# A change to a kernel

A Trainium2 kernel in raw Bass. Each change is traced through the code before it is run; then its result is given, and at the end why.

## The inputs

From the reference program:

~~~python
D_MODEL = 1024
BATCH = 1
SEQ = 512
DEPTH = 1
N_META = 16
RET_HEADS = 4
RET_QK_HEAD = 128
RET_V_HEAD = 256
RET_CHUNK = 128
ROPE_BASE = 10000.0
HY_WIDTH = D_MODEL
HY_SHORT_CONV = 3
HY_EMB_DIM = 33
HY_FILTER_ORDER = 64
HY_FAST_DECAY_PCT = 0.3
HY_SLOW_DECAY_PCT = 1.5
HY_DECAY_TARGET = 1e-2
N_EXPERTS = 16
EC_CAPACITY = 2
D_FF_EXPERT = 2 * D_MODEL
RMS_EPS = 1e-6
RET_QK_W = RET_HEADS * RET_QK_HEAD
RET_V_W = RET_HEADS * RET_V_HEAD
IN_SPLITS = (RET_QK_W, RET_QK_W, RET_V_W, RET_V_W, 3 * HY_WIDTH, D_MODEL, D_MODEL)
IN_PROJ_W = sum(IN_SPLITS)
kernel_name = 'hybrid_retention_hyena_ecmoe_encoder'
_drawn_inputs = setup_inputs
def setup_inputs(seed: int = 0) -> dict:
    key = jax.random.key(seed)
    ks = iter(jax.random.split(key, 40))
    f32 = jnp.float32
    L = DEPTH
    def nrm(shape, scale):
        return jax.random.normal(next(ks), shape, f32) * scale
    hh = jnp.arange(RET_HEADS, dtype=f32)
    decay_base = jnp.log(2.0 ** (5.0 + hh) - 1.0)
    return {
        'x': nrm((BATCH, SEQ, D_MODEL), 1.0),
        'meta_tokens': nrm((N_META, D_MODEL), 1.0),
        'norm1_g': 1.0 + nrm((L, D_MODEL), 0.01),
        'w_in': nrm((L, D_MODEL, IN_PROJ_W), D_MODEL ** -0.5),
        'ret_decay_fwd': decay_base[None] + nrm((L, RET_HEADS), 0.1),
        'ret_decay_bwd': decay_base[None] + nrm((L, RET_HEADS), 0.1),
        'ret_head_norm_g': 1.0 + nrm((L, RET_V_W), 0.01),
        'w_ret_out': nrm((L, RET_V_W, D_MODEL), RET_V_W ** -0.5),
        'hy_conv_w': nrm((L, HY_SHORT_CONV, 3 * HY_WIDTH), HY_SHORT_CONV ** -0.5),
        'hy_conv_b': nrm((L, 3 * HY_WIDTH), 0.01),
        'hy_filt_w1': nrm((L, HY_EMB_DIM, HY_FILTER_ORDER), HY_EMB_DIM ** -0.5),
        'hy_filt_b1': nrm((L, HY_FILTER_ORDER), 0.01),
        'hy_filt_w2': nrm((L, HY_FILTER_ORDER, HY_FILTER_ORDER), HY_FILTER_ORDER ** -0.5),
        'hy_filt_b2': nrm((L, HY_FILTER_ORDER), 0.01),
        'hy_filt_w3': nrm((L, HY_FILTER_ORDER, HY_FILTER_ORDER), HY_FILTER_ORDER ** -0.5),
        'hy_filt_b3': nrm((L, HY_FILTER_ORDER), 0.01),
        'hy_filt_freq': 1.0 + nrm((L, HY_FILTER_ORDER), 0.01),
        'hy_filt_w4': nrm((L, HY_FILTER_ORDER, 2 * HY_WIDTH), 0.1 * HY_FILTER_ORDER ** -0.5),
        'hy_skip': nrm((L, HY_WIDTH), 1.0),
        'w_hy_out': nrm((L, HY_WIDTH, D_MODEL), HY_WIDTH ** -0.5),
        'w_o': nrm((L, D_MODEL, D_MODEL), D_MODEL ** -0.5),
        'norm2_g': 1.0 + nrm((L, D_MODEL), 0.01),
        'w_router': nrm((L, D_MODEL, N_EXPERTS), D_MODEL ** -0.5),
        'w_exp_gate': nrm((L, N_EXPERTS, D_MODEL, D_FF_EXPERT), D_MODEL ** -0.5),
        'w_exp_up': nrm((L, N_EXPERTS, D_MODEL, D_FF_EXPERT), D_MODEL ** -0.5),
        'w_exp_down': nrm((L, N_EXPERTS, D_FF_EXPERT, D_MODEL), D_FF_EXPERT ** -0.5),
        'final_norm_g': 1.0 + nrm((D_MODEL,), 0.01),
    }
def setup_inputs(seed=0):
    import zlib
    import numpy as np
    out = dict(_drawn_inputs(seed))
    spreads = {}
    factors = {'norm1_g': 4.359,
     'ret_head_norm_g': 64.0,
     'hy_conv_b': 5.168,
     'hy_filt_b1': 8.0,
     'hy_filt_b2': 8.0,
     'hy_filt_b3': 8.0,
     'hy_filt_freq': 8.0,
     'norm2_g': 40.832,
     'final_norm_g': 31.413}
    for name, (base, spread) in spreads.items():
        noise = np.random.default_rng([zlib.crc32(name.encode()), seed]).standard_normal(out[name].shape)
        drawn = base * np.exp(spread * noise) if base else spread * noise
        out[name] = __import__('jax').numpy.asarray(drawn.astype(out[name].dtype))
    for name, factor in factors.items():
        out[name] = (out[name] * factor).astype(out[name].dtype)
    return out
~~~

## The kernel

This version passes the check below. Parts that the changes do not touch are left out, as marked.

~~~python
from contextlib import ExitStack
import concourse.bass as bass
from concourse import mybir
F32 = mybir.dt.float32
F16 = mybir.dt.float16
BF16 = mybir.dt.bfloat16
U32 = mybir.dt.uint32
ALU = mybir.AluOpType
ACT = mybir.ActivationFunctionType
AX_X = mybir.AxisListType.X
D, SEQ, NMETA, HEADS, DK, DV = 1024, 512, 16, 4, 128, 256
T = SEQ + NMETA
E, FF = 16, 2048
CAP = 2 * T // E
ROUNDS = -(-CAP // 8)
EPS = 1e-6
# ... lines 17 to 22 stand in the diff
HALF = 512
UW = TS[-1][0] + T
U0 = TS[-1][0]
W_S = 2.0 ** 8
Z_S = 2.0 ** -2
F_S = 2.0 ** 6
G_S = 2.0 ** -8
# ... lines 30 to 40 left out
F_W1, F_W2, F_W3, F_B, F_FQ, N_FP = 0, 64, 128, 192, 195, 196
def chunk_list():
    out = []
    for hf in range(2):
        for part in (1, 2, 0):
# ... lines 46 to 58 left out
MOE_CH = 12
RING = 4
# ... lines 61 to 66 stand in the diff
        jobs.append((name, sem, count))
    u = 0
# ... lines 69 to 71 left out
    for hf in range(2):
        for part in range(3):
            for i in range(4):
                u += 1
# ... lines 76 to 89 stand in the diff
                    add(("Y", hf, i), "y_done", hf * 4 + i + 1)
    for i in range(8):
# ... lines 92 to 124 left out
JOBS = job_list()
AT = {name: n for n, (name, _, _) in enumerate(JOBS)}
NJ = len(JOBS)
LAST_JOB = []
for _n in range(NCH):
# ... lines 130 to 139 left out
    elif _n < C_O:
        _g = "GA" if _n < C_B else "GB"
        _c, _o = divmod(_n - (C_A if _n < C_B else C_B), 2)
        LAST_JOB.append(AT[(("YA" if _n < C_B else "YB") if _o else _g, 2 * _c + 1)])
    else:
        LAST_JOB.append(AT[("WO", _n - C_O, NT - 1)])
# ... lines 146 to 153 stand in the diff
        "idx_found cols_in x_in xe_done chain w_hi w_lo xcur_hi xcur_lo "
        "chunk_used psum_free hidt_hi hidt_lo ye_ready rows_landed "
        "fin_sq fin_root fin_inv fin_ready").split()
def build(nc, A, out, xn2_rows, h_rows):
    ctx = ExitStack()
    with ctx:
        base = (nc.sbuf_base + 63) // 64 * 64
        SM, XN, YA, YB = 0, 4096, 4096 + 21120, 4096 + 2 * 21120
        RAW = YB + 16896
        SPL = RAW + 24576
        TOP = SPL + 24576
# ... lines 165 to 167 left out
        def sb(name, shape, dt, off):
            return nc.alloc_sbuf_tensor_at(name, shape, dt, offset=base + off)
        S = {n: ctx.enter_context(nc.semaphore("s_" + n)) for n in SEMS}
# ... lines 171 to 173 left out
        ps_all = ctx.enter_context(nc.psum_tensor("ps_all", [128, 4096], F32))
        par = sb("par", [128, N_PAR], F32, SM)
        con = sb("con", [128, N_CON], F32, SM + 1024)
        ident = sb("ident", [128, 128], F32, SM + 1056)
# ... lines 178 to 190 left out
        gate = sb("gate", [CAP, E], F32, SM + 3904)
# ... lines 192 to 201 stand in the diff
        hid = sb("hid", [128, 16 * CAP], F32, XN + 10560)
        ye = sb("ye", [CAP, D], F32, XN + 14784)
        xg = sb("xg", [CAP, D], F32, YA)
        hidt_end = sb("hidt_end", [128, 2, 16 * CAP], F16, YA + 4096)
# ... lines 206 to 213 left out
        g2b = sb("g2b", [128, D], F32, SLATE)
        junk2 = sb("junk2", [128, D], F32, SLATE + 4096)
        xn2t = sb("xn2t", [128, KD, T], F32, SLATE + 8192)
        work = sb("work", [E, T], F32, SLATE + 8192 + 16896)
# ... lines 218 to 236 stand in the diff
        rot = [sb(f"rot{i}", [128, T], F32, TOP + 8512 + 2112 * i) for i in range(2)]
        sqb = sb("sqb", [128, 2, T], F32, TOP + 12736)
        rs = sb("rs", [128, HEADS, T], F32, TOP)
# ... lines 240 to 251 left out
        def pair(n, a=0, b=1024, p=128):
            q = n % 4
            return ps_all[0:p, 1024 * q + a:1024 * q + b]
        def full(n, p0=0, p1=128):
            q = n % 4
            return ps_all[p0:p1, 1024 * q + P0:1024 * q + P0 + T]
# ... lines 258 to 277 left out
        def _(sp):
            sp.dma_start(htok[0:NMETA, 0, :], A["meta_tokens"]).then_inc(S["h_tok"], 16)
            sp.dma_start(htok[:, 1:NT, :], A["x"][0].rearrange("(k p) d -> p k d", p=128)).then_inc(S["h_tok"], 16)
            def load_chunk(n):
                if n >= 3:
                    sp.wait_ge(S["raw_lo"], n - 2)
                name, c0 = CHUNKS[n]
                sp.dma_start(raw[n % 3][:, :, :], w[name][:, :, c0:c0 + CW]).then_inc(raw_in[n % 3], 16)
            def load_first(c):
                src = gate_src(0, c) if c < 4 else up_src(0, c - 4)
                sp.dma_start(slot_dst(c, 2), src).then_inc(slot_in[c % SLOTS], 16)
            for n in range(NCH):
                load_chunk(n)
# ... lines 291 to 298 stand in the diff
                if n == 12:
                    sp.wait_ge(S["tile_done"], AT[("Z", 1, NT - 1)] + 1)
                    sp.dma_start(cosT[:, :], A["c_cos"]).then_inc(S["tables"], 16)
                    sp.dma_start(sinT[:, :], A["c_sin"]).then_inc(S["tables"], 16)
                    sp.dma_start(utab[:, :], A["c_u"]).then_inc(S["tables"], 16)
                if n >= C_A + 1 and n < C_A + 5:
                    if n == C_A + 1:
                        sp.wait_ge(S["yain_split"], KD)
                    load_first(n - C_A - 1)
                if n == C_B + 2:
                    sp.wait_ge(S["tile_done"], AT[("YA", KD - 1)] + 1)
                    sp.dma_start(h[0:NMETA, 0, :], A["meta_tokens"]).then_inc(S["h_again"], 16)
                    sp.dma_start(h[:, 1:NT, :], A["x"][0].rearrange("(k p) d -> p k d", p=128)).then_inc(S["h_again"], 16)
            sp.wait_ge(S["tile_done"], AT[("YB", KD - 1)] + 1)
            sp.dma_start(g2b[:, :], A["norm2_g"][0].partition_broadcast(128)).then_inc(S["g2_row"], 16)
            sp.wait_ge(S["tile_done"], AT[("WO", 3, NT - 1)] + 1)
# ... lines 315 to 333 left out
            sp.wait_ge(S["rows_landed"], 32 + 16 * E)
            for k in range(1, NT):
                sp.dma_start(hfin[:, k - 1, :], h_rows[TS[k][0]:TS[k][0] + 128, :]).then_inc(h_back[k - 1], 16)
            for k in range(1, NT):
                sp.wait_ge(S["fin_ready"], k)
                sp.dma_start(out[0, 128 * (k - 1):128 * k, :], hfin[:, k - 1, :]).then_inc(S["out_stored"], 16)
            sp.wait_ge(S["out_stored"], 16 * (NT - 1))
        @block.gpsimd
# ... lines 342 to 375 stand in the diff
            pool.wait_ge(S["h_add"], 4 * NT)
# ... lines 377 to 403 left out
        def _(act):
# ... lines 405 to 414 left out
                    act.wait_ge(S["tile_done"], LAST_JOB[n - 3] + 1)
# ... lines 416 to 431 left out
            def u_evac(u):
                hf, r = divmod(u, 12)
                part, i = divmod(r, 4)
                j = AT[("U", hf, (1, 2, 0).index((1, 2, 0)[part]), i)]
                ct = (8, 16, 0)[part] + 4 * hf + i
                act.wait_ge(S["tile_done"], j + 1)
# ... lines 438 to 442 left out
            for j in range(KD):
                act.wait_ge(S["tile_done"], AT[("X", j)] + 1)
                nc.scalar.activation(xnt[:, j, 0, :], full(AT[("X", j)]), ACT.Copy,
                                     scale=par[:, C_G1 + j:C_G1 + j + 1]).then_inc(S["x_hi"], 1)
# ... lines 447 to 450 left out
            for hf in range(2):
                for part in range(3):
                    for c in range(2):
# ... lines 454 to 486 stand in the diff
            nc.scalar.activation(dec[:, 8:16], dec[:, 0:8], ACT.Ln, bias=ones[:, 0:1]).then_inc(S["dec_ln"], 1)
# ... lines 488 to 496 left out
                    act.wait_ge(S["tile_done"], j + 1)
# ... lines 498 to 501 left out
                    act.wait_ge(S["tile_done"], j + 1)
                    if hh:
                        act.wait_ge(S["tile_done"], AT[("N", hh - 1)] + 1)
# ... lines 505 to 507 left out
                act.wait_ge(S["tile_done"], j + 1)
# ... lines 509 to 512 left out
                    act.wait_ge(S["tile_done"], AT[("GR", j)] + 1)
# ... lines 514 to 521 left out
                    act.wait_ge(S["tile_done"], AT[("GA", j)] + 1)
# ... lines 523 to 529 left out
                    act.wait_ge(S["tile_done"], AT[("GB", j)] + 1)
# ... lines 531 to 546 left out
                    act.wait_ge(S["tile_done"], AT[("YB", KD - 1)] + 1)
# ... lines 548 to 551 left out
                act.wait_ge(S["tile_done"], AT[("XT", j)] + 1)
# ... lines 553 to 580 left out
            act.wait_ge(S["tile_done"], AT[("WO", 3, NT - 1)] + 1)
# ... lines 582 to 621 left out
        def _(dve):
            chain = [0]
            def link(ins):
                chain[0] += 1
                ins.then_inc(S["chain"], 1)
                dve.wait_ge(S["chain"], chain[0])
# ... lines 628 to 646 left out
                dve.wait_ge(S["tile_done"], j + 1)
# ... lines 648 to 668 left out
            def conv(u):
                hf, r = divmod(u, 12)
                part, i = divmod(r, 4)
# ... lines 672 to 676 left out
                if part == 0:
                    nc.vector.scalar_tensor_tensor(zt_c[:, i, :], up[:, 2:T + 2], w2, ac[:, :], ALU.mult, ALU.add).then_inc(S["u_used"], 1)
                    return
                link(nc.vector.scalar_tensor_tensor(ac[:, :], up[:, 2:T + 2], w2, ac[:, :], ALU.mult, ALU.add))
                if part == 1:
                    dve.wait_ge(S["u_used"], 12 * hf + i + 1)
                    nc.vector.tensor_tensor(zt_c[:, i, :], zt_c[:, i, :], ac[:, :], ALU.mult).then_inc(S["u_used"], 1)
                else:
                    n = 4 * hf + i
                    dve.wait_ge(S["y_done"], n + 1)
# ... lines 687 to 743 stand in the diff
            dve.wait_ge(S["tile_done"], AT[("Y", 1, 3)] + 1)
# ... lines 745 to 754 left out
                dve.wait_ge(S["tile_done"], j + 1)
# ... lines 756 to 780 left out
                    dve.wait_ge(S["tile_done"], j + 1)
# ... lines 782 to 800 left out
                    dve.wait_ge(S["tile_done"], AT[("YA", j)] + 1)
                    dve.wait_ge(S["gate_ready"], j + 1)
                    nc.vector.scalar_tensor_tensor(mix32[:, j, :], full(AT[("YA", j)]), MIX_S / (W_S * YA_S), sgt[j % 2][:, :],
                                                   ALU.mult, ALU.mult).then_inc(S["mix_a"], 1)
# ... lines 805 to 808 left out
                    dve.wait_ge(S["tile_done"], AT[("YB", j)] + 1)
# ... lines 810 to 812 left out
                    nc.vector.scalar_tensor_tensor(tb[j % 2][:, :], full(AT[("YB", j)]), MIX_S / (W_S * YB_S), sgt[j % 2][:, :],
                                                   ALU.mult, ALU.mult).then_inc(S["mix_b"], 1)
# ... lines 815 to 826 left out
                    dve.wait_ge(S["tile_done"], j + 1)
# ... lines 828 to 837 left out
            dve.wait_ge(S["tile_done"], j + 1)
# ... lines 839 to 850 left out
            dve.wait_ge(S["tile_done"], j + 1)
# ... lines 852 to 862 left out
            dve.wait_ge(S["tile_done"], j + 1)
# ... lines 864 to 913 left out
        def _(pe):
            def begin(name):
                n = AT[name]
                if n >= 4:
                    _, sem, count = JOBS[n - 4]
                    pe.wait_ge(S[sem], count)
                return n
            def end(ins):
                ins.then_inc(S["tile_done"], 1)
            def wide(n, p, terms, before=lambda i: None):
                for i, (l, r) in enumerate(terms):
                    before(i)
                    for a, b, c in ((0, CUT, P0), (CUT, T, 512)):
                        last = nc.tensor.matmul(pair(n, c, c + b - a, p), l, r[:, a:b],
                                                start=i == 0, stop=i == len(terms) - 1)
                return last
            def three(l, r):
                return [(l[0], r[0]), (l[0], r[1]), (l[1], r[0])]
# ... lines 932 to 937 left out
            def tokens(n, c, k, src):
                s0, p = TS[k]
                ws = wsp[c % 3]
                i = 0
                for kk in range(KD):
                    for l, r in three([src[:, kk, q, s0:s0 + p] for q in range(2)], [ws[:, q, kk, :] for q in range(2)]):
                        last = nc.tensor.matmul(pair(n, 0, CW, p), l, r, start=i == 0, stop=i == 3 * KD - 1)
# ... lines 945 to 961 left out
            for j in range(KD):
                n = begin(("X", j))
                pe.wait_ge(S["hs_ready"], NT)
                for k, (s0, p) in enumerate(TS):
                    c = P0 + s0
                    last = nc.tensor.transpose(pair(n, c, c + p), htok[0:p, k, 128 * j:128 * j + 128], ident[0:p, 0:p])
# ... lines 968 to 970 left out
            for hf in range(2):
                for part in range(3):
                    for i in range(4):
                        c = 6 * hf + 2 * part + i // 2
                        chunk(c)
                        n = begin(("U", hf, part, i))
# ... lines 977 to 1032 stand in the diff
                end(project(n, C_Q + i // 2, i % 2, xnt))
            for c in range(4):
# ... lines 1035 to 1131 left out
            def down(q, src, at):
                i = q % RING
                for s in range(4):
                    t = 4 * q + s
                    l = [src[:, p, CAP * t:CAP * t + CAP] for p in range(2)]
                    for n in range(2):
# ... lines 1138 to 1141 left out
                        last = nc.tensor.matmul(dst, l[1], wh[i][:, f:f + 512], start=False, stop=t == 15)
# ... lines 1143 to 1178 left out
                down(q, hidt_end, 1536)
# ... lines 1180 to 1198 stand in the diff
    deltas = np.abs(np.linspace(min_decay, max_decay, D)).astype(f32)
    wnd = (np.exp(-(tn[:, None] * deltas[None, :]).astype(np.float64)) * F_S).astype(f32)
# ... lines 1201 to 1207 stand in the diff
    cos, sin = np.cos(ra) / W_S, np.sin(ra) / W_S
    con = np.zeros((128, N_CON), f32)
    for k, (s0, p) in enumerate(TS):
# ... lines 1211 to 1218 stand in the diff
        "c_u": (np.arange(UW)[None, :] - U0 - np.arange(128)[:, None]).astype(f32),
# ... lines 1220 to 1242 left out
    arrays.update(p_par=p_par, p_filt=p_filt)
# ... lines 1244 to 1255 left out
~~~

## The check

Each version is built for the chip and then run in the instruction-level simulator with its race detector on. The run must end, and the outputs must be finite and agree with the reference within bounds. A version can fail by a data race, a semaphore race, a deadlock, NaN or inf, wrong values, a read of memory that it has not written, or a refusal by the build. The simulator fills memory that was never written with NaN and refuses most reads of bytes that still belong to an earlier tile.

## Change 1, to the kernel above

~~~diff
--- before.py
+++ after.py
@@ -17,6 +17,11 @@
 KD = D // 128
 TS = [(0, NMETA)] + [(NMETA + 128 * i, 128) for i in range(SEQ // 128)]
 NT = len(TS)
+HT = T // 2
+KT = HT // 3
+NK = T // KT
+FS = [(0, 128), (128, 128), (256, 16), (272, 128), (400, 128)]
+GF = 272
 CUT = TS[3][0]
 P0 = 512 - CUT
 CW = 256
@@ -61,6 +66,7 @@
 SLOTS = 6
 BANKS = 3
 TIL = 6
+FL_AT = ((0, 1), (2, 3), (4, 5), ())
 def job_list():
     jobs = []
     def add(name, sem, count):
@@ -76,14 +82,15 @@
                 add(("U", hf, part, i), "u_evac", 2 * u)
                 if hf == 0 and part == 0 and i in (1, 3):
                     add(("H", (i + 1) // 2), "filt_arg", 1 + (i + 1) // 2)
-            if part == 0:
-                for k in range(NT):
-                    add(("FL", hf, k), "filt_win", hf * NT + k + 1)
+                if part == 1:
+                    for k in FL_AT[i]:
+                        add(("FL", hf, k), "filt_win", 2 * (hf * NK + k) + 2)
             if part == 1:
-                for f in range(NT):
-                    add(("G", hf, f), "g_evac", hf * NT + f + 1)
-                for k in range(NT):
-                    add(("ZT", hf, k), "zt_split", hf * NT + k + 1)
+                for g in range(4):
+                    add(("G", hf, g), "g_fold", hf * 4 + g + 1)
+                add(("GM", hf), "g_mid", hf + 1)
+                for k in range(3):
+                    add(("ZT", hf, k), "zt_split", hf * 3 + k + 1)
                 for f in range(NT):
                     add(("Z", hf, f), "z_mul", hf * NT + f + 1)
                 for i in range(4):
@@ -146,8 +153,8 @@
 SEMS = ("consts filt_params dft_fwd dft_inv win tables rows2 h_tok h_again g2_row gf_row out_stored "
         "rms1_sq rms1_root rms1_inv hs_ready x_hi x_split border conv_w "
         "raw_hi raw_lo tile_done filt_arg filt_red sin_ready "
-        "u_evac u_step u_used filt_win filt_sum filt_hi filt_lo g_evac z_ready zt_hi zt_split "
-        "z_skip z_mul p_sum p_hi p_lo y_done yb_prod yb_hi yb_split "
+        "u_evac u_step u_used w4_ready filt_win filt_hi filt_lo g_odd g_fold g_mid z_fold zt_hi zt_split "
+        "z_skip z_mul p_sub p_sum p_hi p_lo y_done yb_prod yb_hi yb_split "
         "dec_exp dec_ln dec_neg mask_arg mask_ready rot_mul rot_a rot_ready v_evac sc_ready sq_ready rms_root rms_inv "
         "silu_ready og_ready yain_prod yain_hi yain_split gate_ready mix_a mix_b mix_sum mix_hi mix_split h_add "
         "rms2_sq rms2_root rms2_inv xn2_ready xn2_saved xt_evac lg_zero logits_in lg_sub lg_exp lg_aff work_in "
@@ -192,10 +199,12 @@
         tok = sb("tok", [CAP, E], U32, SM + 3968)
         xnt = sb("xnt", [128, KD, 2, T], F16, XN)
         xn2 = sb("xn2", [128, NT, D], F32, XN)
-        dft_f = sb("dft_f", [128, NT, 4, T], F16, YA)
+        dft_g = sb("dft_g", [128, NK, 4, GF], F16, YA)
+        dft_z = [sb("dft_zc", [128, 3, 2, T], F16, YA + 13056), sb("dft_zs", [128, 3, 2, T], F16, TOP + 82880)]
         yain = sb("yain", [128, KD, 2, T], F16, YA)
         h = sb("h", [128, NT, D], F32, YA)
         ybin = sb("ybin", [128, KD, 2, T], F16, YB)
+        zeo = sb("zeo", [128, 2, 4, HT], F32, YB + 8448)
         xcur = sb("xcur", [128, KD, 2, CAP], F16, XN)
         hidt = sb("hidt", [128, 2, 16 * CAP], F16, XN + 2112)
         sg = sb("sg", [128, 16 * CAP], F32, XN + 6336)
@@ -218,19 +227,20 @@
         upad = [sb(f"upad{i}", [128, T + 2], F32, TOP + 2144 * i) for i in range(2)]
         acc = [sb(f"acc{i}", [128, T], F32, TOP + 4288 + 2112 * i) for i in range(2)]
         zt_c = sb("zt_c", [128, 4, T], F32, TOP + 8512)
-        fp_ = sb("filt_sum_parts", [128, NT, 2, HALF], F16, TOP + 16960)
-        fm_ = sb("filt_dif_parts", [128, NT, 2, HALF], F16, TOP + 27200)
-        zt_t = sb("zt_t", [128, NT, 2, HALF], F16, TOP + 16960)
+        fp_ = sb("filt_sum_parts", [128, NK, 2, HALF], F16, TOP + 16960)
+        fm_ = sb("filt_dif_parts", [128, NK, 2, HALF], F16, TOP + 29248)
+        zt_t = sb("zt_t", [128, 3, 2, 2, HALF], F16, TOP + 16960)
         htok = sb("htok", [128, NT, D], F32, TOP + 16960)
-        gsp = sb("gsp", [128, NT, 2, HALF], F32, TOP + 37440)
-        psp = sb("psp", [128, NT, 4, HALF], F16, TOP + 37440)
-        win = sb("win_t", [128, NT, HALF], F32, TOP + 37440)
-        feat = sb("feat", [33, T], F32, TOP + 37440 + 10240)
-        fpar = sb("fpar", [64, N_FP], F32, TOP + 37440 + 12352)
-        hdn = sb("hdn", [64, T], F32, TOP + 57920)
-        w4 = sb("w4", [64, 2 * D], F32, TOP + 60032)
-        dft_i = sb("dft_i", [128, NT, 4, T], F16, TOP + 68224)
+        gsp = sb("gsp", [128, NT, 2, HALF], F32, TOP + 41536)
+        psp = sb("psp", [128, NT, 4, HALF], F16, TOP + 41536)
+        win = sb("win_t", [128, NK, HALF], F32, TOP + 41536)
+        feat = sb("feat", [33, T], F32, TOP + 53824)
+        fpar = sb("fpar", [64, N_FP], F32, TOP + 55936)
+        hdn = sb("hdn", [64, T], F32, TOP + 62016)
+        w4 = sb("w4", [64, 2 * D], F32, TOP + 64128)
+        dft_y = sb("dft_y", [128, NT, 4, HT], F16, TOP + 72320)
         tmp = [sb(f"tmp{i}", [128, HALF], F32, TOP + 89344 + 2048 * i) for i in range(4)]
+        tmz = tmp + [sb(f"tmz{i}", [128, HALF], F32, TOP + 29248 + 2048 * i) for i in range(4)]
         farg = sb("farg", [64, T], F32, TOP + 89344)
         frnd = sb("frnd", [64, T], F32, TOP + 89344 + 2112)
         junk = sb("junk", [128, D], F32, TOP + 89344 + 4224 - 4224)
@@ -291,8 +301,10 @@
                 if n == 1:
                     sp.dma_start(w4[:, :], A["hy_filt_w4"][0]).then_inc(S["filt_params"], 16)
                     sp.dma_start(win[:, :, :], A["c_win"][:, :, 0, :]).then_inc(S["win"], 16)
-                    sp.dma_start(dft_f[:, :, :, :], A["c_dft_f"]).then_inc(S["dft_fwd"], 16)
-                    sp.dma_start(dft_i[:, :, :, :], A["c_dft_i"]).then_inc(S["dft_inv"], 16)
+                    sp.dma_start(dft_g[:, :, :, :], A["c_dft_g"]).then_inc(S["dft_fwd"], 16)
+                    for a in range(2):
+                        sp.dma_start(dft_z[a][:, :, :, :], A["c_dft_z"][a]).then_inc(S["dft_fwd"], 16)
+                    sp.dma_start(dft_y[:, :, :, :], A["c_dft_y"]).then_inc(S["dft_inv"], 16)
                 if n == 7:
                     sp.wait_ge(S["tile_done"], AT[("Y", 0, 3)] + 1)
                     sp.dma_start(win[:, :, :], A["c_win"][:, :, 1, :]).then_inc(S["win"], 16)
@@ -342,34 +354,32 @@
         def _(pool):
             nc.gpsimd.memset(ones[:, :], 1.0).then_inc(S["border"], 1)
             for hf in range(2):
-                for k in range(NT):
-                    p = TS[k][1]
-                    n = hf * NT + k
-                    pool.wait_ge(S["filt_win"], n + 1)
-                    if n:
-                        pool.wait_ge(S["filt_lo"], 2 * n)
-                        pool.wait_ge(S["filt_hi"], 2 * n)
-                    nc.gpsimd.tensor_tensor(tmp[2][0:p, :], tmp[0][0:p, :], tmp[1][0:p, :], ALU.add).then_inc(S["filt_sum"], 1)
-                    nc.gpsimd.tensor_tensor(tmp[3][0:p, :], tmp[0][0:p, :], tmp[1][0:p, :], ALU.subtract).then_inc(S["filt_sum"], 1)
+                for k in range(NK):
                     for i, dst in enumerate((fp_, fm_)):
-                        pool.wait_ge(S["filt_hi"], 2 * n + i + 1)
-                        pool.wait_ge(S["filt_sum"], 2 * n + i + 1)
-                        nc.gpsimd.tensor_tensor(dst[0:p, k, 1, :], tmp[2 + i][0:p, :], dst[0:p, k, 0, :], ALU.subtract).then_inc(S["filt_lo"], 1)
+                        n = 2 * (hf * NK + k) + i
+                        pool.wait_ge(S["filt_hi"], n + 1)
+                        nc.gpsimd.tensor_tensor(dst[0:KT, k, 1, :], tmp[2 * (k % 2) + i][0:KT, :], dst[0:KT, k, 0, :],
+                                                ALU.subtract).then_inc(S["filt_lo"], 1)
                 pool.wait_ge(S["consts"], 48)
-                pool.wait_ge(S["tile_done"], AT[("ZT", hf, NT - 1)] + 1)
                 for i in range(4):
                     c = C_SK + 4 * hf + i
+                    pool.wait_ge(S["u_used"], 12 * hf + 4 + i + 1)
+                    if hf:
+                        pool.wait_ge(S["tile_done"], AT[("ZT", 0, 2)] + 1)
+                    nc.gpsimd.tensor_tensor(zeo[:, 0, i, :], zt_c[:, i, HT:T], zt_c[:, i, HT - 1::-1], ALU.add).then_inc(S["z_fold"], 1)
+                    nc.gpsimd.tensor_tensor(zeo[:, 1, i, :], zt_c[:, i, HT:T], zt_c[:, i, HT - 1::-1], ALU.subtract).then_inc(S["z_fold"], 1)
+                    pool.wait_ge(S["z_fold"], 8 * hf + 2 * i + 2)
                     nc.gpsimd.tensor_scalar(zt_c[:, i, :], zt_c[:, i, :], par[:, c:c + 1], None, ALU.mult).then_inc(S["z_skip"], 1)
                 for f in range(NT):
-                    p = TS[f][1]
+                    p = FS[f][1]
                     n = hf * NT + f
+                    tz = tmz[4 * (f % 2):4 * (f % 2) + 4]
                     pool.wait_ge(S["z_mul"], n + 1)
-                    nc.gpsimd.tensor_tensor(tmp[0][0:p, :], tmp[0][0:p, :], tmp[1][0:p, :], ALU.subtract).then_inc(S["p_sum"], 1)
-                    nc.gpsimd.tensor_tensor(tmp[2][0:p, :], tmp[2][0:p, :], tmp[3][0:p, :], ALU.add).then_inc(S["p_sum"], 1)
-                    for i in range(2):
-                        pool.wait_ge(S["p_hi"], 2 * n + i + 1)
-                        pool.wait_ge(S["p_sum"], 2 * n + i + 1)
-                        nc.gpsimd.tensor_tensor(psp[0:p, f, 2 * i + 1, :], tmp[2 * i][0:p, :], psp[0:p, f, 2 * i, :], ALU.subtract).then_inc(S["p_lo"], 1)
+                    nc.gpsimd.tensor_tensor(tz[0][0:p, :], tz[0][0:p, :], tz[1][0:p, :], ALU.subtract).then_inc(S["p_sub"], 1)
+                    pool.wait_ge(S["p_hi"], 2 * n + 1)
+                    nc.gpsimd.tensor_tensor(psp[0:p, f, 3, :], tz[2][0:p, :], psp[0:p, f, 2, :], ALU.subtract).then_inc(S["p_lo"], 1)
+                    pool.wait_ge(S["p_hi"], 2 * n + 2)
+                    nc.gpsimd.tensor_tensor(psp[0:p, f, 1, :], tz[0][0:p, :], psp[0:p, f, 0, :], ALU.subtract).then_inc(S["p_lo"], 1)
             for i in range(8):
                 pool.wait_ge(S["rot_mul"], i + 1)
                 nc.gpsimd.tensor_tensor(qk[:, i, :], rot[0][:, :], rot[1][:, :], ALU.add).then_inc(S["rot_ready"], 1)
@@ -454,33 +464,39 @@
                         raw_hi(6 * hf + 2 * part + c + 2)
                         for i in (2 * c, 2 * c + 1):
                             u_evac(12 * hf + 4 * part + i)
+                            if part == 1:
+                                for k in FL_AT[i]:
+                                    for a, dst in enumerate((fp_, fm_)):
+                                        act.wait_ge(S["filt_win"], 2 * (hf * NK + k) + a + 1)
+                                        nc.scalar.activation(dst[0:KT, k, 0, :], tmp[2 * (k % 2) + a][0:KT, :], ACT.Copy).then_inc(S["filt_hi"], 1)
                             if part == 2:
                                 n = 4 * hf + i
                                 act.wait_ge(S["yb_prod"], n + 1)
                                 nc.scalar.activation(ybin[:, n, 0, :], acc[(12 * hf + 8 + i) % 2][:, :], ACT.Copy).then_inc(S["yb_hi"], 1)
                         if hf == 0 and part == 0:
                             sine(c + 1)
-                    if part == 0:
-                        for k in range(NT):
-                            p, n = TS[k][1], hf * NT + k
-                            for i, dst in enumerate((fp_, fm_)):
-                                act.wait_ge(S["filt_sum"], 2 * n + i + 1)
-                                nc.scalar.activation(dst[0:p, k, 0, :], tmp[2 + i][0:p, :], ACT.Copy).then_inc(S["filt_hi"], 1)
                     if part == 1:
+                        for g in range(4):
+                            act.wait_ge(S["tile_done"], AT[("G", hf, g)] + 1)
+                            if g >= 2:
+                                act.wait_ge(S["g_fold"], hf * 4 + g - 1)
+                            nc.scalar.activation(tmp[g % 2][:, :], pair(AT[("G", hf, g)], 512, 1024), ACT.Copy, scale=G_S).then_inc(S["g_odd"], 1)
+                        j = AT[("GM", hf)]
+                        p = FS[2][1]
+                        act.wait_ge(S["tile_done"], j + 1)
+                        nc.scalar.activation(gsp[0:p, 2, :, :].rearrange("p a n -> p (a n)"), pair(j, p=p), ACT.Copy, scale=G_S).then_inc(S["g_mid"], 1)
+                        for k in range(3):
+                            j = AT[("ZT", hf, k)]
+                            act.wait_ge(S["tile_done"], j + 1)
+                            nc.scalar.activation(zt_t[0:KT, k, 0, :, :].rearrange("p a n -> p (a n)"), pair(j, p=KT), ACT.Copy,
+                                                 scale=Z_S).then_inc(S["zt_hi"], 1)
                         for f in range(NT):
-                            p, j = TS[f][1], AT[("G", hf, f)]
-                            act.wait_ge(S["tile_done"], j + 1)
-                            nc.scalar.activation(gsp[0:p, f, :, :].rearrange("p a n -> p (a n)"), pair(j, p=p), ACT.Copy,
-                                                 scale=G_S).then_inc(S["g_evac"], 1)
-                        for k in range(NT):
-                            p, j = TS[k][1], AT[("ZT", hf, k)]
-                            act.wait_ge(S["tile_done"], j + 1)
-                            nc.scalar.activation(zt_t[0:p, k, 0, :], pair(j, 0, HALF, p), ACT.Copy, scale=Z_S).then_inc(S["zt_hi"], 1)
-                        for f in range(NT):
-                            p, n = TS[f][1], hf * NT + f
-                            for i in range(2):
-                                act.wait_ge(S["p_sum"], 2 * n + i + 1)
-                                nc.scalar.activation(psp[0:p, f, 2 * i, :], tmp[2 * i][0:p, :], ACT.Copy).then_inc(S["p_hi"], 1)
+                            p, n = FS[f][1], hf * NT + f
+                            tz = tmz[4 * (f % 2):4 * (f % 2) + 4]
+                            act.wait_ge(S["p_sum"], n + 1)
+                            nc.scalar.activation(psp[0:p, f, 2, :], tz[2][0:p, :], ACT.Copy).then_inc(S["p_hi"], 1)
+                            act.wait_ge(S["p_sub"], n + 1)
+                            nc.scalar.activation(psp[0:p, f, 0, :], tz[0][0:p, :], ACT.Copy).then_inc(S["p_hi"], 1)
             raw_hi(C_Q + 2)
             nc.scalar.activation(dec[:, 0:8], par[:, C_DF:C_DF + 8], ACT.Exp, scale=-1.0).then_inc(S["dec_exp"], 1)
             act.wait_ge(S["dec_exp"], 1)
@@ -687,57 +703,79 @@
                     nc.vector.scalar_tensor_tensor(ac[:, :], ac[:, :], YB_S, zt_c[:, i, :], ALU.mult, ALU.mult).then_inc(S["yb_prod"], 1)
                     dve.wait_ge(S["yb_hi"], n + 1)
                     nc.vector.tensor_tensor(ybin[:, n, 1, :], ac[:, :], ybin[:, n, 0, :], ALU.subtract).then_inc(S["u_used"], 1)
+            def window(hf, k):
+                n, j = hf * NK + k, AT[("FL", hf, k)]
+                dve.wait_ge(S["tile_done"], j + 1)
+                if k >= 2 or hf:
+                    dve.wait_ge(S["filt_lo"], 2 * n - 2)
+                if hf and k < 2:
+                    dve.wait_ge(S["p_lo"], 2 * NT)
+                for i in range(2):
+                    t = tmp[2 * (k % 2) + i]
+                    ins = nc.vector.tensor_tensor(t[0:KT, :], pair(j, 512 * i, 512 * i + 512, KT), win[0:KT, k, :], ALU.mult)
+                    if k == 0:
+                        link(ins)
+                        if i:
+                            nc.vector.tensor_tensor(tmp[0][0:1, :], tmp[0][0:1, :], t[0:1, :], ALU.add).then_inc(S["filt_win"], 2)
+                    else:
+                        ins.then_inc(S["filt_win"], 1)
             for hf in range(2):
                 for part in range(3):
                     for c in range(2):
                         raw_lo(6 * hf + 2 * part + c + 2)
                         for i in (2 * c, 2 * c + 1):
                             conv(12 * hf + 4 * part + i)
+                            if part == 1:
+                                if i == 0:
+                                    dve.wait_ge(S["win"], 16 * (hf + 1))
+                                for k in FL_AT[i]:
+                                    window(hf, k)
                         if hf == 0 and part == 0:
                             filt_arg(c + 1)
-                    if part == 0:
-                        dve.wait_ge(S["win"], 16 * (hf + 1))
-                        if hf == 0:
-                            dve.wait_ge(S["sin_ready"], 3)
-                        for k in range(NT):
-                            p, n, j = TS[k][1], hf * NT + k, AT[("FL", hf, k)]
+                            if c == 0:
+                                link(nc.vector.tensor_tensor(w4[:, 0:D], w4[:, 0:D], w4[:, D:2 * D], ALU.add))
+                                nc.vector.scalar_tensor_tensor(w4[:, D:2 * D], w4[:, D:2 * D], -2.0, w4[:, 0:D], ALU.mult, ALU.add).then_inc(S["w4_ready"], 1)
+                    if part == 1:
+                        for g in range(4):
+                            j, (part_, a) = AT[("G", hf, g)], divmod(g, 2)
+                            dve.wait_ge(S["g_odd"], hf * 4 + g + 1)
+                            odd = tmp[g % 2][:, :]
+                            link(nc.vector.scalar_tensor_tensor(gsp[:, part_, a, :], pair(j, 0, 512), G_S, odd, ALU.mult, ALU.add))
+                            if a == 0:
+                                ins = nc.vector.scalar_tensor_tensor(gsp[:, 3 + part_, a, :], pair(j, 0, 512), G_S, odd, ALU.mult, ALU.subtract)
+                            else:
+                                ins = nc.vector.scalar_tensor_tensor(gsp[:, 3 + part_, a, :], pair(j, 0, 512), -G_S, odd, ALU.mult, ALU.add)
+                            ins.then_inc(S["g_fold"], 1)
+                        for k in range(3):
+                            n, j = hf * 3 + k, AT[("ZT", hf, k)]
+                            dve.wait_ge(S["zt_hi"], n + 1)
+                            nc.vector.scalar_tensor_tensor(zt_t[0:KT, k, 1, :, :].rearrange("p a n -> p (a n)"), pair(j, p=KT), Z_S,
+                                                           zt_t[0:KT, k, 0, :, :].rearrange("p a n -> p (a n)"),
+                                                           ALU.mult, ALU.subtract).then_inc(S["zt_split"], 1)
+                        dve.wait_ge(S["filt_lo"], 2 * NK * (hf + 1))
+                        dve.wait_ge(S["g_mid"], hf + 1)
+                        dve.wait_ge(S["g_fold"], 4 * (hf + 1))
+                        for f in range(NT):
+                            p, n, j = FS[f][1], hf * NT + f, AT[("Z", hf, f)]
+                            tz = tmz[4 * (f % 2):4 * (f % 2) + 4]
                             dve.wait_ge(S["tile_done"], j + 1)
-                            if n:
-                                dve.wait_ge(S["filt_sum"], 2 * n)
-                            if k == 0 and hf:
-                                dve.wait_ge(S["p_lo"], 2 * n)
-                            link(nc.vector.tensor_tensor(tmp[0][0:p, :], pair(j, 0, 512, p), win[0:p, k, :], ALU.mult))
-                            if k == 0:
-                                link(nc.vector.tensor_tensor(tmp[1][0:p, :], pair(j, 512, 1024, p), win[0:p, k, :], ALU.mult))
-                                nc.vector.memset(tmp[1][0:1, :], 0.0).then_inc(S["filt_win"], 1)
-                            else:
-                                nc.vector.tensor_tensor(tmp[1][0:p, :], pair(j, 512, 1024, p), win[0:p, k, :], ALU.mult).then_inc(S["filt_win"], 1)
-                    if part == 1:
-                        for k in range(NT):
-                            p, n, j = TS[k][1], hf * NT + k, AT[("ZT", hf, k)]
-                            dve.wait_ge(S["zt_hi"], n + 1)
-                            nc.vector.scalar_tensor_tensor(zt_t[0:p, k, 1, :], pair(j, 0, HALF, p), Z_S, zt_t[0:p, k, 0, :],
-                                                           ALU.mult, ALU.subtract).then_inc(S["zt_split"], 1)
-                        dve.wait_ge(S["filt_lo"], 2 * NT * (hf + 1))
-                        dve.wait_ge(S["filt_hi"], 2 * NT * (hf + 1))
-                        dve.wait_ge(S["g_evac"], NT * (hf + 1))
-                        for f in range(NT):
-                            p, n, j = TS[f][1], hf * NT + f, AT[("Z", hf, f)]
-                            dve.wait_ge(S["tile_done"], j + 1)
-                            if f:
-                                dve.wait_ge(S["p_lo"], 2 * n)
+                            if f >= 2:
+                                dve.wait_ge(S["p_lo"], 2 * n - 2)
                             for t, (a, b) in enumerate(((0, 0), (1, 1), (0, 1), (1, 0))):
-                                ins = nc.vector.tensor_tensor(tmp[t][0:p, :], pair(j, 512 * a, 512 * a + 512, p), gsp[0:p, f, b, :], ALU.mult)
-                                if t < 3:
-                                    link(ins)
-                                else:
-                                    ins.then_inc(S["z_mul"], 1)
+                                ins = nc.vector.tensor_tensor(tz[t][0:p, :], pair(j, 512 * a, 512 * a + 512, p), gsp[0:p, f, b, :], ALU.mult)
+                            ins.then_inc(S["z_mul"], 1)
+                            dve.wait_ge(S["z_mul"], n + 1)
+                            nc.vector.tensor_tensor(tz[2][0:p, :], tz[2][0:p, :], tz[3][0:p, :], ALU.add).then_inc(S["p_sum"], 1)
                         dve.wait_ge(S["z_skip"], 4 * hf + 4)
+                        y_s = 1.0 / (T * Z_S * F_S * G_S)
                         for i in range(4):
                             j = AT[("Y", hf, i)]
                             dve.wait_ge(S["tile_done"], j + 1)
-                            nc.vector.scalar_tensor_tensor(zt_c[:, i, :], full(j), 1.0 / (T * Z_S * F_S * G_S), zt_c[:, i, :],
-                                                           ALU.mult, ALU.add).then_inc(S["y_done"], 1)
+                            late, early = zt_c[:, i, HT:T], zt_c[:, i, HT - 1::-1]
+                            nc.vector.scalar_tensor_tensor(late, pair(j, 0, HT), y_s, late, ALU.mult, ALU.add)
+                            link(nc.vector.scalar_tensor_tensor(early, pair(j, 0, HT), y_s, early, ALU.mult, ALU.add))
+                            nc.vector.scalar_tensor_tensor(late, pair(j, 512, 512 + HT), y_s, late, ALU.mult, ALU.add)
+                            nc.vector.scalar_tensor_tensor(early, pair(j, 512, 512 + HT), -y_s, early, ALU.mult, ALU.add).then_inc(S["y_done"], 1)
             dve.wait_ge(S["dec_ln"], 1)
             link(nc.vector.tensor_scalar(dec[:, 16:20], dec[:, 8:12], -1.0, None, ALU.mult))
             dve.wait_ge(S["tables"], 48)
@@ -977,56 +1015,76 @@
                         end(project(n, c, i % 2, xnt))
                         if hf == 0 and part == 0 and i in (1, 3):
                             filt((i + 1) // 2)
-                    if part == 0:
-                        pe.wait_ge(S["sin_ready"], 3)
-                        for k, (s0, p) in enumerate(TS):
+                        if part != 1:
+                            continue
+                        if hf == 0 and i == 0:
+                            pe.wait_ge(S["sin_ready"], 3)
+                            pe.wait_ge(S["w4_ready"], 1)
+                        for k in FL_AT[i]:
                             n = begin(("FL", hf, k))
                             for a in range(2):
-                                last = nc.tensor.matmul(pair(n, 512 * a, 512 * a + 512, p), hdn[:, s0:s0 + p],
+                                last = nc.tensor.matmul(pair(n, 512 * a, 512 * a + 512, KT), hdn[:, KT * k:KT * k + KT],
                                                         w4[:, D * a + HALF * hf:D * a + HALF * hf + HALF], start=True, stop=True)
                             end(last)
                     if part != 1:
                         continue
-                    def spectrum(n, f, srcs):
-                        f0, fp = TS[f]
+                    def filter_sum(n, at, f0, fp, a, tiles):
+                        src = (fp_, fm_)[a]
+                        for k in tiles:
+                            for i, (l, r) in enumerate(three([dft_g[0:KT, k, 2 * a + q, f0:f0 + fp] for q in range(2)],
+                                                             [src[0:KT, k, q, :] for q in range(2)])):
+                                last = nc.tensor.matmul(pair(n, at, at + HALF, fp), l, r, start=k == tiles[0] and i == 0,
+                                                        stop=k == tiles[-1] and i == 2)
+                        return last
+                    pe.wait_ge(S["dft_fwd"], 48)
+                    pe.wait_ge(S["filt_lo"], 2 * NK * (hf + 1))
+                    pe.wait_ge(S["filt_hi"], 2 * NK * (hf + 1))
+                    for g in range(4):
+                        n = begin(("G", hf, g))
+                        f0, fp = FS[g // 2]
+                        filter_sum(n, 512, f0, fp, g % 2, (3, 4, 5))
+                        end(filter_sum(n, 0, f0, fp, g % 2, (0, 1, 2)))
+                    n = begin(("GM", hf))
+                    f0, fp = FS[2]
+                    filter_sum(n, 0, f0, fp, 0, (0, 1, 2, 3, 4, 5))
+                    end(filter_sum(n, 512, f0, fp, 1, (0, 1, 2, 3, 4, 5)))
+                    pe.wait_ge(S["z_fold"], 8 * hf + 8)
+                    for k in range(3):
+                        n = begin(("ZT", hf, k))
                         for a in range(2):
-                            i = 0
-                            for k, (s0, p) in enumerate(TS):
-                                for l, r in three([dft_f[0:p, k, 2 * a + q, f0:f0 + fp] for q in range(2)],
-                                                  [srcs[a][0:p, k, q, :] for q in range(2)]):
-                                    last = nc.tensor.matmul(pair(n, 512 * a, 512 * a + 512, fp), l, r, start=i == 0, stop=i == 3 * NT - 1)
-                                    i += 1
+                            for i in range(4):
+                                c = 512 * a + 128 * i
+                                last = nc.tensor.transpose(pair(n, c, c + 128, KT), zeo[:, a, i, KT * k:KT * k + KT], ident[:, :])
+                        end(last)
+                    pe.wait_ge(S["zt_split"], 3 * (hf + 1))
+                    pe.wait_ge(S["zt_hi"], 3 * (hf + 1))
+                    for f, (f0, fp) in enumerate(FS):
+                        n = begin(("Z", hf, f))
+                        for a in range(2):
+                            for k in range(3):
+                                for i, (l, r) in enumerate(three([dft_z[a][0:KT, k, q, f0:f0 + fp] for q in range(2)],
+                                                                 [zt_t[0:KT, k, q, a, :] for q in range(2)])):
+                                    last = nc.tensor.matmul(pair(n, 512 * a, 512 * a + 512, fp), l, r, start=k == 0 and i == 0, stop=k == 2 and i == 2)
+                        end(last)
+                    pe.wait_ge(S["dft_inv"], 16)
+                    def inverse(n, i, f):
+                        fp = FS[f][1]
+                        for a in range(2):
+                            for t, (l, r) in enumerate(three([psp[0:fp, f, 2 * a + q, 128 * i:128 * i + 128] for q in range(2)],
+                                                             [dft_y[0:fp, f, 2 * a + q, :] for q in range(2)])):
+                                last = nc.tensor.matmul(pair(n, 512 * a, 512 * a + HT), l, r, start=f == 0 and t == 0, stop=f == NT - 1 and t == 2)
                         return last
-                    pe.wait_ge(S["dft_fwd"], 16)
-                    pe.wait_ge(S["filt_lo"], 2 * NT * (hf + 1))
-                    pe.wait_ge(S["filt_hi"], 2 * NT * (hf + 1))
-                    for f in range(NT):
-                        n = begin(("G", hf, f))
-                        end(spectrum(n, f, (fp_, fm_)))
-                    pe.wait_ge(S["u_used"], 12 * hf + 8)
-                    for k, (s0, p) in enumerate(TS):
-                        n = begin(("ZT", hf, k))
-                        for i in range(4):
-                            last = nc.tensor.transpose(pair(n, 128 * i, 128 * i + 128, p), zt_c[:, i, s0:s0 + p], ident[:, :])
-                        end(last)
-                    pe.wait_ge(S["zt_split"], NT * (hf + 1))
-                    pe.wait_ge(S["zt_hi"], NT * (hf + 1))
-                    for f in range(NT):
-                        n = begin(("Z", hf, f))
-                        end(spectrum(n, f, (zt_t, zt_t)))
-                    pe.wait_ge(S["dft_inv"], 16)
-                    def product_there(i):
-                        if i % 6 == 0:
-                            pe.wait_ge(S["p_lo"], 2 * (NT * hf + i // 6 + 1))
-                            pe.wait_ge(S["p_hi"], 2 * (NT * hf + i // 6 + 1))
                     for i in range(4):
                         n = begin(("Y", hf, i))
-                        terms = []
-                        for f, (_, fp) in enumerate(TS):
-                            for a in range(2):
-                                terms += three([psp[0:fp, f, 2 * a + q, 128 * i:128 * i + 128] for q in range(2)],
-                                               [dft_i[0:fp, f, 2 * a + q, :] for q in range(2)])
-                        end(wide(n, 128, terms, product_there))
+                        for f in range(NT - 1):
+                            if i == 0:
+                                pe.wait_ge(S["p_lo"], 2 * (NT * hf + f + 1))
+                                pe.wait_ge(S["p_hi"], 2 * (NT * hf + f + 1))
+                            inverse(n, i, f)
+                    pe.wait_ge(S["p_lo"], 2 * NT * (hf + 1))
+                    pe.wait_ge(S["p_hi"], 2 * NT * (hf + 1))
+                    for i in range(4):
+                        end(inverse(AT[("Y", hf, i)], i, NT - 1))
             for i in range(8):
                 chunk(C_Q + i // 2)
                 n = begin(("QK", i))
@@ -1180,19 +1238,26 @@
 def shape_tables():
     import numpy as np
     f32 = np.float32
-    def tiles(a):
-        o = np.zeros((128, NT) + a.shape[1:], a.dtype)
-        for k, (s0, p) in enumerate(TS):
+    half = np.arange(128)
+    freq = np.concatenate([half, 128 + half, 256 + np.arange(16), T - 1 - half, T - 129 - half])
+    th = np.pi * (freq + 0.5) / T
+    order = np.concatenate([np.arange(0, T, 2), np.arange(1, T, 2)])
+    def split(a):
+        hi = a.astype(np.float16)
+        return [hi, (a - hi).astype(np.float16)]
+    def rows(a, spans):
+        o = np.zeros((128, len(spans)) + a.shape[1:], a.dtype)
+        for k, (s0, p) in enumerate(spans):
             o[:p, k] = a[s0:s0 + p]
         return o
-    th = 2 * np.pi * (np.arange(T) + 0.5) / (2 * T)
-    ang = np.outer(np.arange(T), th)
-    parts = []
-    for a in (np.cos(ang), np.sin(ang)):
-        hi = a.astype(np.float16)
-        parts += [hi, (a - hi).astype(np.float16)]
-    fwd = tiles(np.stack(parts, 1))
-    inv = tiles(np.stack([p.T for p in parts], 1))
+    times = [(KT * k, KT) for k in range(NK)]
+    ang = np.outer(order, th[:GF])
+    cos_g = np.cos(ang)
+    cos_g[0] = 0.5
+    fwd_g = rows(np.stack(split(cos_g) + split(np.sin(ang)), 1), times)
+    ang = np.outer(np.arange(HT) + 0.5, th)
+    fwd_z = np.stack([rows(np.stack(split(a), 1), times[:3]) for a in (np.cos(ang), np.sin(ang))])
+    inv = rows(np.stack(split(np.cos(ang).T) + split(np.sin(ang).T), 1), FS)
     t = np.arange(T, dtype=f32)
     tn = t / f32(T - 1)
     max_decay, min_decay = np.log(1e-2) / 0.3, np.log(1e-2) / 1.5
@@ -1201,7 +1266,7 @@
     bands = 16
     fr = np.linspace(1e-4, bands - 1, bands).astype(f32)
     fa = ((f32(2 * np.pi) * t / f32(T))[:, None] * fr[None, :]).astype(f32).astype(np.float64)
-    feat = np.concatenate([tn[:, None], np.cos(fa), -np.sin(fa)], 1).astype(f32).T
+    feat = np.concatenate([tn[:, None], np.cos(fa), -np.sin(fa)], 1).astype(f32)[order].T
     half = DK // 2
     inv_f = (10000.0 ** (-(np.arange(half, dtype=f32) / f32(half)).astype(np.float64))).astype(f32)
     ra = (t[:, None] * inv_f[None, :]).astype(f32).astype(np.float64).T
@@ -1211,8 +1276,8 @@
         con[:, C_TOK + k] = s0 + np.arange(128)
     con[:, C_EPS] = EPS
     return {
-        "c_dft_f": fwd, "c_dft_i": inv,
-        "c_win": tiles(wnd.reshape(T, 2, HALF)),
+        "c_dft_g": fwd_g, "c_dft_z": fwd_z, "c_dft_y": inv,
+        "c_win": rows(wnd.reshape(T, 2, HALF)[order], times),
         "c_feat": feat, "c_con": con, "c_ident": np.eye(128, dtype=f32),
         "c_cos": np.concatenate([cos, cos]).astype(f32),
         "c_sin": np.concatenate([sin, -sin]).astype(f32),
~~~

### Trace

1. Hunks in order.
- Constants: `HT=264`, `KT=88`, `NK=6`, `GF=272`, and `FS` spans 128/128/16/128/128.
- `job_list`: FL jobs follow U jobs of part 1 (`FL_AT`). G becomes 4 jobs plus GM, and ZT becomes 3.
- `SEMS`: `filt_sum` and `g_evac` go; `w4_ready g_odd g_fold g_mid z_fold p_sub` come.
- Buffers: `dft_g`, `dft_z`, `dft_y`, `zeo` and `tmz` are new. `fp_`, `fm_`, `zt_t` are reshaped, and `gsp`/`psp`/`win`/`feat`/`fpar`/`hdn`/`w4` move.
- SP: table loads, `dft_fwd` now reaching 48.
- Pool: filter sums leave, zeo folds arrive, product order changes.
- ACT: filter high parts move into part 1; G odd, GM and wide ZT evacuations.
- DVE: `window`, w4 sum/difference, G folding, Z into two buffer sets, four-op Y.
- PE: FL placement, split G, ZT from zeo, frequency-outer Y.
- Host tables: permuted times, mirrored frequencies, half-sample centred angles.

2. Space from TOP: `fp_` 16960–29248 (6·2·512·2=12288), `fm_` –41536, `gsp`/`psp` –62016 (20480), `hdn` –64128, `w4` –72320, `dft_y` –82880 (10560), `dft_z[1]` –89216, `tmp` from 89344. `win` is 41536–53824, `feat` –55936, `fpar` –56720, inside the gsp range. In YA, `dft_g` takes 13056 and `dft_z[0]` 6336, ending at 19392 of 21120. `zeo` is YB+8448–16896, over ybin entries 4–7. The only overlaps are deliberate and need ordering.

3. FL counts. `window(0,0)` adds 2 to `filt_win` on its third instruction; every other k adds 1 twice. ACT waits for 1 and 2 at k=0, 3 and 4 at k=1; FL releases at 2, 4, …, 12. A compute increment of 2: the Trainium skill's quick reference gives compute semaphores as incrementing by 1, while its DMA rules are the ones with a stated multiple. Whether the builder refuses 2 is not settled by a printed line; it stays a modest risk.

4. Do FL buffers recycle safely? k=2 reuses tmp[0:2] and waits `filt_lo >= 2`, which is both low parts of k=0; Pool reached those only after `filt_hi`. At k=5, n=5, the wait is 8, completing n=3. For hf=1, k=0, n=6: `filt_lo >= 10` and `p_lo >= 10`, so the first half's products no longer need tmp. The removed `filt_sum` waits have no remaining reader.

5. Can FL deadlock? PE order is U0 FL0 FL1 U1 FL2 FL3 U2 FL4 FL5 U3, matching `job_list`. FL2 needs U0's evacuation; U2 needs FL1's `filt_win`. DVE at i=1 needs ACT's k=0 high part, which ACT issued at i=0 after DVE's i=0 windows. No cycle. `win` for hf=1 waits on Y(0,3), which needs only chunks 0–5.

6. w4: DVE writes a+b under `link`, then `-2b + (a+b) = a-b`; PE waits `w4_ready`. Is w4 loaded by then? The operation follows `filt_arg(1)`, which consumes an H result. PE's old FL read w4 with no new `filt_params` wait, so an earlier PE wait covered it; that line is left out. The tile result orders DVE behind that wait if it sits in or before filt(1).

7. Time zero: fp and fm hold fwd±bwd. Row 0 of tmp[0] becomes their sum, 2·fwd, and `cos_g[0] = 0.5` restores fwd. Sine at time zero is 0, so fm row 0 does not matter.

8. G: `pair(n,512)` sums tiles 3–5 (odd times), `pair(n,0)` tiles 0–2. At π−θ cosine gives E−O and sine O−E, as coded. Tiles 3 and 4 list T−1−h and T−129−h, the mirrors of tiles 0 and 1. ACT overwrites tmp[g%2] at g=2 only after `g_fold` 1 (hf=0). PE waited for `filt_lo` 12, so tmp is free at g=0, and win has been read before gsp covers it. ACT reads the odd bank and DVE the even one after `g_odd`.

9. zeo: Pool waits `u_used` 12hf+5+i, so zt_c[i] is final. The old ZT wait before `z_skip` went, but PE no longer reads zt_c and Pool waits `z_fold` 8hf+2i+2 before multiplying. hf=1 waits ZT(0,2). The reversed slice `HT - 1::-1` names 263..0, all written; the Vector page names step −1 as a known element step. Whether the builder's slicing accepts it is not printed. ybin 4–7 is written only after the second half's y_done.

10. ZT yields [88,1024] over two banks; zt_t takes 12288 bytes over fp_, whose last reader GM precedes ZT on PE. ACT reads, then DVE waits `zt_hi`.

11. Z: four multiplies carry no `link`, only the last increments `z_mul`. Could tz[2] be unfinished when DVE adds tz[2]+tz[3]? DVE waits on the fourth's completion; the Trainium skill's VectorE page says a held pipeline drains after each op but that this alone does not make a read safe, and that a semaphore or one intervening op does. Here tz[2] has both behind it. Pool's tz[0], tz[1] were issued earlier still on the strict FIFO.

12. tmz 4–7 lie over fm_, dead once GM is done. f=2 waits `p_lo` 2n−2, finishing f=0. ACT's first `p_hi` is part 2 after `p_sum`, its second part 0 after `p_sub`; Pool's lows use 2n+1 and 2n+2 accordingly. psp[f] covers gsp[f], whose reads precede `z_mul`.

13. A remaining doubt: cosT, sinT and utab load after Z(1,4) is finished on PE, while tmz 4–7 are still used for f=3. Their addresses are left out, so no collision is shown.

14. Y: four jobs hold q=0..3, all eight banks. Y3's `begin` waits on Z4. Each bank has its own start at f=0 and stop at f=4, so interleaving clears no neighbour. Ends run Y0..Y3, keeping `tile_done` order. DVE computes late=E+O, early=E−O. The second late operation follows the linked early one, two instructions after the first write. Scale 1/T and centred angles agree with the folding.

15. No fault follows from printed lines. The riskiest access is the tmz reuse of fm_, closed by DVE's `g_mid` wait before the Z multiplies. Residual risks are the reversed slice, the increment of 2, and the unseen table addresses. The forecast is a pass.

Verdict before the run: it passes the check (chance of passing: 73 in 100).

### Result

The version passed the check. It also gave the right result on a Trainium2 chip.

## Why change 1 passed

A near version failed with a data race:

~~~text
RaceCondition: Single-core race (core 0)
READ(gsp_118) without proper synchronization with prior op WRITE(psp_119) which is Activation instruction #66, but this READ is only synchronized with Activation instructions through #65.
Prior Instruction I-847 : ACT Activation wait:S[s_p_sum]>=1 out=[dt.float16@psp_119_set+1024:[[10240, 128], [1, 512]]] in=[dt.float32@tmp2_128_set:[[512, 128], [1, 512]], 0, 1, 0] func=ActivationFunctionType.Copy  update:S[s_p_hi]++1
[cut]
~~~

From that version to this one:

~~~diff
--- before.py
+++ after.py
@@ -762,9 +762,9 @@
                             if f >= 2:
                                 dve.wait_ge(S["p_lo"], 2 * n - 2)
-                            link(nc.vector.tensor_tensor(tz[2][0:p, :], pair(j, 0, 512, p), gsp[0:p, f, 1, :], ALU.mult))
-                            link(nc.vector.tensor_tensor(tz[3][0:p, :], pair(j, 512, 1024, p), gsp[0:p, f, 0, :], ALU.mult))
+                            for t, (a, b) in enumerate(((0, 0), (1, 1), (0, 1), (1, 0))):
+                                ins = nc.vector.tensor_tensor(tz[t][0:p, :], pair(j, 512 * a, 512 * a + 512, p), gsp[0:p, f, b, :], ALU.mult)
+                            ins.then_inc(S["z_mul"], 1)
+                            dve.wait_ge(S["z_mul"], n + 1)
                             nc.vector.tensor_tensor(tz[2][0:p, :], tz[2][0:p, :], tz[3][0:p, :], ALU.add).then_inc(S["p_sum"], 1)
-                            link(nc.vector.tensor_tensor(tz[0][0:p, :], pair(j, 0, 512, p), gsp[0:p, f, 0, :], ALU.mult))
-                            nc.vector.tensor_tensor(tz[1][0:p, :], pair(j, 512, 1024, p), gsp[0:p, f, 1, :], ALU.mult).then_inc(S["z_mul"], 1)
                         dve.wait_ge(S["z_skip"], 4 * hf + 4)
                         y_s = 1.0 / (T * Z_S * F_S * G_S)
~~~

`gsp` and `psp` both start at `TOP + 41536`, with 4096 bytes per `f` in each. `psp[0:p, f, 2, :]` fills bytes 2048–3071 of its `f`. `gsp[0:p, f, 1, :]` fills bytes 2048–4095. ACT's first product write therefore lands on filter values, and it waits only for `p_sum`.

Here all four multiplies that read `gsp` come first. The last carries `ins.then_inc(S["z_mul"], 1)`, and `dve.wait_ge(S["z_mul"], n + 1)` stands before the add that raises `p_sum`. So `p_sum` implies that the reads are over.

The near version added `tz[2]` and `tz[3]` and raised `p_sum` first, then read `gsp` for `tz[0]` and `tz[1]`. Its message names the ACT write at `psp_119_set+1024` (1024 two-byte elements are 2048 bytes), released by `wait:S[s_p_sum]>=1`, against a read of `gsp_118`. The reader is not printed. It is likely the `tz[1]` multiply on `gsp[0:p, f, 1, :]`, since the `tz[0]` one reads bytes 0–2047.

The deciding rule, from the code and the message: a release that lets another engine overwrite shared bytes must follow every read of them. Before the change, Pool raised `p_sum` after `z_mul`, which gave that order. The near version on a chip: not run.

The trace in hindsight. The forecast was right. Steps 11 and 12 decide it, but only together. Step 12 notes "whose reads precede `z_mul`", which orders Pool. ACT's first write waits for `p_sum`, and step 11's wait on the fourth multiply puts that after the reads. The trace never joins the two, and step 15 ranks the `tmz` reuse of `fm_` as riskiest instead of this overlay.

One label in step 1 is false: Y is not "frequency-outer". The code loops over the four Y jobs outside the first four frequencies, and only the last frequency is split off into a second loop over the jobs. Step 1's list of removed semaphores also omits `z_ready`. Neither bears on the verdict. The recounted space sums, the `filt_lo` waits 2, 8 and 10, and the job order agree with the code.

The pass settles step 3's increment of 2, which the build accepted although the Trainium skill's quick reference says 1, and step 9's reversed slice. Steps 6 and 13 rested on left-out lines, the `filt_params` wait and the table addresses; no failure came from either.

To carry over. When a change lets a partial result be released early on one engine, check whether the released write lands on bytes that the releasing engine still has to read, as with two tensors at one offset, and that the signal follows the last such read.
